# A change to a kernel

A Trainium2 kernel in Tile. Each change is traced through the code before it is run; then its result is given, and at the end why.

## The inputs

From the reference program:

~~~python
D_MODEL = 1024
BATCH = 1
SEQ = 256
DEPTH = 2
DEC_BATCH = 8
DEC_SEQ = 1
PAST_LEN = 256
PAGE_SIZE = 128
HEAD_DIM = 64
MIX_WIDTH = D_MODEL
A_HEADS = (MIX_WIDTH // 2) // HEAD_DIM
A_WIDTH = A_HEADS * HEAD_DIM
B_WIDTH = MIX_WIDTH - A_WIDTH
B_GROUPS = 4
B_GROUP_DIM = B_WIDTH // B_GROUPS
CHUNK = 128
MOBA_BLOCK = 256
MOBA_TOPK = 3
ROPE_THETA = 500000.0
ROPE_DIMS = HEAD_DIM // 4
C_HEADS = (MIX_WIDTH // 2) // HEAD_DIM
C_WIDTH = C_HEADS * HEAD_DIM
D_WIDTH = MIX_WIDTH - C_WIDTH
POOL_WINDOWS = (2, 4, 8, 16)
POOL_GROUPS = len(POOL_WINDOWS)
POOL_GROUP_DIM = D_WIDTH // POOL_GROUPS
POOL_STATE = max(POOL_WINDOWS) - 1
Q_BLOCK = 128
D_FF = ((8 * D_MODEL // 3 + 255) // 256) * 256
CONV_W = 3
EPS = 1e-6
kernel_name = "moba_gmlp_stickbreaking_pool_convffn_step"
~~~

The reference program's inputs, by name, type and shape:

~~~text
x_prompt: float32 [1, 256, 1024]
x_sample: float32 [8, 1, 1024]
cache_l0_kv: float32 [20, 128, 2, 8, 64]
cache_l1_kv: float32 [20, 128, 2, 8, 64]
page_table: int32 [8, 2]
state_l1_pool: float32 [8, 15, 512]
state_ffn_conv: float32 [2, 8, 2, 2816]
l0_norm: float32 [1024]
l0_w_in: float32 [1024, 2560]
l0_sgu_gain: float32 [512]
l0_sgu_w: float32 [4, 128, 128]
l0_sgu_b: float32 [4, 128]
l0_w_out: float32 [1024, 1024]
l1_norm: float32 [1024]
l1_w_in: float32 [1024, 2048]
l1_pool_w: float32 [4, 128, 128]
l1_pool_scale: float32 [512]
l1_w_out: float32 [1024, 1024]
ffn_norm: float32 [2, 1024]
ffn_w_gate: float32 [2, 1024, 2816]
ffn_w_up: float32 [2, 1024, 2816]
ffn_conv_w: float32 [2, 3, 2816]
ffn_conv_b: float32 [2, 2816]
ffn_w_down: float32 [2, 2816, 1024]
final_norm: float32 [1024]
~~~

## The kernel

This version passes the check below.

~~~python
from contextlib import ExitStack
import numpy as np
import concourse.bass as bass
import concourse.tile as tile
from concourse import mybir
from concourse._compat import with_exitstack
F32 = mybir.dt.float32
F32R = mybir.dt.float32r
BF16 = mybir.dt.bfloat16
I32 = mybir.dt.int32
AF = mybir.ActivationFunctionType
ALU = mybir.AluOpType
AX = mybir.AxisListType
PSUM = bass.MemoryType.PSUM
P = 128
D = 1024
KD = D // P
SEQ = 256
NS = 8
T = SEQ + NS
HD = 64
NH = 8
PAST = 256
PAGE = 128
NPG = PAST // PAGE
NPHYS = 20
DFF = 2816
NF = DFF // P
EPS = 1e-6
MMB = 4
KQ = 5
WARM = 12
YD = ((0, 1), (1, 3), (3, 5), (5, 7), (7, 8))
NEG = -1e30
SCALE = HD ** -0.5
POOLW = (2, 4, 8, 16)
NST = 15
def _split_order(ms, ks, group):
    half = len(ks) // 2
    out = []
    head, rest = ms[:group], ms[group:]
    for part in (ks[:half], ks[half:]):
        for m in head:
            out += [(m, k) for k in part]
    for m in rest:
        out += [(m, k) for k in ks]
    return out
def _phases():
    k8 = list(range(KD))
    in0 = [(n, t) for n in ("bv", "q", "k", "bu", "v") for t in range(4)]
    q0 = [(m, k) for k in range(KQ) for m in in0[:4]] + [(m, k) for m in in0[:4] for k in range(KQ, KD)]
    in1 = [(n, t) for n in ("u", "q", "k", "v") for t in range(4)]
    m8 = [("o", t) for t in range(8)]
    kb = [4, 5, 6, 7, 0, 1, 2, 3]
    ff = [(n, j) for j in range(NF) for n in ("g", "u")]
    kf = list(range(NF))
    ph = []
    for l, ins in enumerate((in0, in1)):
        ph.append((f"in{l}", _split_order(ins, k8, 4) if l else q0 + [(m, k) for m in in0[4:] for k in k8]))
        ph.append((f"out{l}", _split_order(m8, kb, 4)))
        ph.append((f"ff{l}", _split_order(ff, k8, 4)))
        ph.append((f"dn{l}", [(m, k) for m in m8 for k in kf]))
    return ph
_PHASES = _phases()
_NB = sum(len(o) for _, o in _PHASES)
C8 = 6
_CHUNKS = [8] * C8 + [16] * ((_NB - 8 * C8) // 16)
assert sum(_CHUNKS) == _NB
_COLS = {"in0": {"q": 0, "k": 4, "v": 8, "bu": 12, "bv": 16}, "in1": {"q": 0, "k": 4, "v": 8, "u": 12}}
def _pack_weights(w_in0, w_out0, w_in1, w_out1, gate, up, down):
    def blocks(w):
        kt, mt = w.shape[0] // P, w.shape[1] // P
        return w.reshape(kt, P, mt, P).transpose(2, 0, 1, 3).reshape(mt * kt, P, P), kt
    mats = {"in0": w_in0, "out0": w_out0, "in1": w_in1, "out1": w_out1}
    for l in range(2):
        mats[f"g{l}"], mats[f"u{l}"], mats[f"dn{l}"] = gate[l], up[l], down[l]
    base, kts, parts, n = {}, {}, [], 0
    for name, w in mats.items():
        b, kts[name] = blocks(w)
        base[name] = n
        parts.append(b)
        n += b.shape[0]
    allb = np.concatenate(parts)
    idx = []
    for ph, order in _PHASES:
        for (n_, t), k in order:
            if ph in _COLS:
                name, m = ph, _COLS[ph][n_] + t
            elif ph.startswith("ff"):
                name, m = n_ + ph[2], t
            else:
                name, m = ph, t
            idx.append(base[name] + m * kts[name] + k)
    out, o = [], 0
    for c in _CHUNKS:
        out.append(allb[np.array(idx[o:o + c])].transpose(1, 0, 2).reshape(-1))
        o += c
    return out
_FIRST = [((0, 2), (0, 1)), ((2, 4), (1, 2)), ((4, 8), (2, 3)), ((8, 12), (3, 4)), ((12, 16), (4, 5)), ((0, 0), (5, 8))]
def _first_cols(i):
    (b, e), (m, n) = _FIRST[i]
    return (KD if i == 0 else 0), (e - b) * P, (n - m) * T
def _pack_first(gain, x, chunks):
    w = np.concatenate([c.reshape(P, -1) for c in chunks[:2]], 1)
    rows = []
    for i, ((b, e), (m, n)) in enumerate(_FIRST):
        rows.append(np.concatenate(([gain] if i == 0 else []) + [w[:, b * P:e * P], x[:, m:n].reshape(P, -1)], 1).reshape(-1))
    return np.concatenate(rows)
_VEC = {}
def _vec_layout():
    o = 0
    for n, w in (("n1", 8), ("f0", 8), ("f1", 8), ("fin", 8), ("sg", 4), ("ps", 4),
                 ("cw", 2 * 3 * NF), ("cb", 2 * NF), ("w00", 4), ("b00", 4)):
        _VEC[n] = (o, w)
        o += w
    return o
_NVEC = _vec_layout()
_CST = {}
def _consts():
    f = np.float32
    parts = []
    def add(name, a):
        full = np.zeros((P, a.shape[1]), f)
        full[: a.shape[0]] = a
        _CST[name] = (sum(x.shape[1] for x in parts), a.shape[1])
        parts.append(full)
    half = 8
    inv = (f(500000.0) ** (-(np.arange(half, dtype=f) * f(2.0) / f(16)))).astype(f)
    pos = np.concatenate([np.arange(SEQ), np.full(NS, PAST)]).astype(f)
    ang = (pos[None, :] * inv[:, None]).astype(f)
    c, s = np.cos(ang.astype(np.float64)).astype(f), np.sin(ang.astype(np.float64)).astype(f)
    C, S = np.ones((P, T), f), np.zeros((P, T), f)
    for b in (0, 64):
        C[b:b + 8], C[b + 8:b + 16] = c, c
        S[b:b + 8], S[b + 8:b + 16] = -s, s
    r = np.arange(P)
    global _ROPE, _EDGE
    _EDGE = np.zeros((P, 384), f)
    _EDGE[r[1:], r[1:]], _EDGE[r, 2 * P + r] = 1, 1
    _ROPE = np.ascontiguousarray(np.concatenate([C, S], 1))
    add("ident", np.eye(P, dtype=f))
    add("m0", np.where(r[None, :] > r[:, None], f(NEG), f(0)).astype(f))
    g32, h32 = r // 32, r % 32
    used = (h32 < 2 * NS)[:, None]
    ts = np.arange(4 * NS)[None, :]
    add("sm", (used & (g32[:, None] == ts // NS) & (h32[:, None] // 2 == ts % NS)).astype(f))
    add("hs", (used & (h32[:, None] % 2 == r[None, :] // HD)).astype(f))
    add("icnt", np.concatenate([np.tile((f(1) / np.minimum(np.arange(16) + 1, w).astype(f))[None, :], (P, 1)) for w in POOLW], 1))
    return np.ascontiguousarray(np.concatenate(parts, 1))
_CST_ARR = _consts()
_INS = [
    ("w", ((_NB - 16) * P * P,)), ("xw", (P * (KD + 16 * P + KD * T),)), ("x", (P, KD * T)), ("vec", (P, _NVEC)), ("cst", _CST_ARR.shape), ("rope", (P, 2 * T)), ("edge", (P, 384)),
    ("kt0", (NPHYS, P, 512)), ("vp0", (NPHYS, P, 512)), ("kt1", (NPHYS, P, 512)), ("vp1", (NPHYS, P, 512)),
    ("cstate", (P, 2 * NF * 2 * NS)), ("pstate", (P, 4 * NS * 16)),
    ("sguw", (P, 512)), ("sgub", (P, 512)), ("poolw", (P, 512)),
]
_OUTS = [
    ("y", (KD, P, T)), ("k0", (P, 4, T)), ("v0", (P, 4, T)), ("bvn", (P, 4, NS)),
    ("k1", (P, 4, T)), ("v1", (P, 4, T)), ("poolp", (P, 4, NST)), ("pools", (P, 4, NS, 16)),
    ("cv0", (P, NF, 10)), ("cv1", (P, NF, 10)), ("cs0", (P, NF, NS)), ("cs1", (P, NF, NS)),
]
@with_exitstack
def tile_decoder_step(ctx: ExitStack, tc: tile.TileContext, a):
    nc = tc.nc
    v, s, g = nc.vector, nc.scalar, nc.gpsimd
    fixed = [False]
    class TensorE:
        @staticmethod
        def keep(i):
            return tc.keep_in_program_order(i) if fixed[0] else i
        def matmul(self, *x, **k):
            return self.keep(nc.tensor.matmul(*x, **k))
        def transpose(self, *x, **k):
            return self.keep(nc.tensor.transpose(*x, **k))
    pe = TensorE()
    con = ctx.enter_context(tc.tile_pool(name="con", bufs=1))
    rawp = ctx.enter_context(tc.tile_pool(name="rawp", bufs=3))
    wsp = ctx.enter_context(tc.tile_pool(name="wsp", bufs=4))
    up = ctx.enter_context(tc.tile_pool(name="up", bufs=24))
    pp = ctx.enter_context(tc.tile_pool(name="pp", bufs=4))
    sm = ctx.enter_context(tc.tile_pool(name="sm", bufs=3))
    psm = ctx.enter_context(tc.tile_pool(name="psm", bufs=MMB, space=PSUM))
    psa = ctx.enter_context(tc.tile_pool(name="psa", bufs=8 - MMB, space=PSUM))
    def f4(name, shape=(P, 4, T), dt=F32):
        return up.tile(list(shape), dt, tag="u", name=name)
    def mv(name):
        return [f4(f"{name}_{x}", dt=F32R) for x in "hl"]
    def hl(tiles, k):
        return tiles[k // 4][0][:, k % 4, :], tiles[k // 4][1][:, k % 4, :]
    def at(name):
        return psa.tile([P, 512], F32, tag="at", name=name)
    X = con.tile([P, KD, T], F32, name="X")
    VEC = con.tile([P, _NVEC], F32, name="VEC")
    CST = con.tile([P, _CST_ARR.shape[1]], F32, name="CST")
    PT = con.tile([1, NS * NPG], I32, name="PT")
    CSTATE = con.tile([P, 2, 2, NF, NS], F32, name="CSTATE")
    C0 = con.tile([P, 2, NF, NS], F32, name="C0")
    PALL = con.tile([P, 4, NS, 16], F32, name="PALL")
    def mmb(name):
        return psm.tile([P, 512], F32, tag="mm", name=name)
    def vec(n):
        o, w = _VEC[n]
        return VEC[:, o:o + w]
    def cst(n):
        o, w = _CST[n]
        return CST[:, o:o + w]
    chunk_of, off = {}, 0
    coff = []
    for ci, c in enumerate(_CHUNKS):
        coff.append(off)
        for t in range(off // 8, (off + c) // 8):
            chunk_of[t] = ci
        off += c
    NT = _NB // 8
    raws, splits = {}, {}
    def late(dst, src):
        tc.keep_in_program_order(nc.sync.dma_start(dst, src))
    def wtiles(tt):
        return [wsp.tile([P, 8 * P], F32R, tag=f"w{x}", name=f"w{x}{tt}") for x in "hl"]
    def raw(ci):
        if ci not in raws:
            n = _CHUNKS[ci] * P
            r = f4(f"raw{ci}", (P, n)) if ci < C8 else rawp.tile([P, n], F32, tag="raw", name=f"raw{ci}")
            o = (coff[ci] - 16) * P * P
            raws[ci] = r
            late(r, a["w"][o:o + P * n].rearrange("(p f) -> p f", p=P))
        return raws[ci]
    LOOK = 3
    pos = [0]
    def split(t):
        for tt in range(len(splits), min(t + (2 if t == 3 else LOOK), NT - 1) + 1):
            ci = chunk_of[tt]
            for c in range(ci, min(ci + 3, len(_CHUNKS))):
                raw(c)
            o = (tt * 8 - coff[ci]) * P
            src = raws[ci][:, o:o + 8 * P]
            h, l = splits[tt] = wtiles(tt)
            s.activation(h, src, AF.Copy)
            v.tensor_tensor(l, src, h.bitcast(F32), ALU.subtract)
        return splits[t]
    spare = (32, 40)
    def run(order, rhs, evac, hooks=None):
        hooks = sorted((hooks or {}).items())
        n = 0
        seen, left, ps = {}, {}, {}
        for m, k in order:
            left[m] = left.get(m, 0) + 1
        for m, k in order:
            i = pos[0]
            pos[0] += 1
            h, l = split(i // 8)
            c = (i % 8) * P
            if m not in ps:
                ps[m] = at(f"mm{i}") if i in spare else psm.tile([P, 512], F32, tag="mm", name=f"mm{i}")
                first = True
            else:
                first = False
            left[m] -= 1
            o = ps[m][:, :T]
            xh, xl = rhs(m, k)
            pe.matmul(o, h[:, c:c + P], xh, start=first, stop=False)
            pe.matmul(o, h[:, c:c + P], xl, start=False, stop=False)
            pe.matmul(o, l[:, c:c + P], xh, start=False, stop=left[m] == 0)
            if left[m] == 0:
                evac(m, o)
            n += 1
            while hooks and n >= round(8 * (hooks[0][0] + 1)):
                for f in hooks.pop(0)[1]:
                    f()
    orders = dict(_PHASES)
    regs = []
    def page_regs(n):
        for i in range(len(regs), len(regs) + n):
            regs.append(nc.sync.value_load(PT[0:1, i:i + 1], min_val=0, max_val=NPHYS - 1))
    CS = f4("ropecs", (P, 2, T))
    first, o = [], 0
    for i in range(len(_FIRST)):
        g_, w_, x_ = _first_cols(i)
        n = g_ + w_ + x_
        r = f4(f"xw{i}", (P, n))
        tc.keep_in_program_order((s if i in (1, 3) else nc.sync).dma_start(r, a["xw"][o:o + P * n].rearrange("(p f) -> p f", p=P)))
        o += P * n
        first.append((r[:, :g_], r[:, g_:g_ + w_], r[:, g_ + w_:].rearrange("p (m t) -> p m t", t=T)))
        if i == 4:
            raw(2)
    tc.keep_in_program_order(s.dma_start(PT, a["pt"]))
    for c in (3, 4):
        raw(c)
        page_regs(2)
    late(CS, a["rope"].rearrange("p (c t) -> p c t", c=2))
    raw(5)
    page_regs(4)
    late(CST, a["cst"])
    raw(6)
    page_regs(4)
    late(VEC, a["vec"])
    page_regs(4)
    GAIN = first[0][0]
    xin = [x[:, i, :] for _, _, x in first for i in range(x.shape[1])]
    tc.keep_in_program_order(s.preload_act_table_set("natural_log_exp_and_others"))
    warm = con.tile([P, 256], BF16, name="warm")
    tc.keep_in_program_order(v.memset(warm, 1.0))
    pw = at("warm")
    for i in range(WARM):
        tc.keep_in_program_order(pe.matmul(pw[:, :256], warm[:, :P], warm, start=i == 0, stop=i == WARM - 1))
    ident = cst("ident")
    ones = con.tile([P, P], F32, name="ones")
    v.memset(ones, 1.0)
    epst = con.tile([P, 1], F32, name="epst")
    v.memset(epst, EPS)
    def operand_tile(dst, m, src, gain, pin=False):
        h, l = dst[0][:, m % 4, :], dst[1][:, m % 4, :]
        i = s.activation(h, src, AF.Copy, scale=gain)
        j = v.scalar_tensor_tensor(l, src, gain, h.bitcast(F32), ALU.mult, ALU.subtract)
        if pin:
            tc.keep_in_program_order(i)
            tc.keep_in_program_order(j)
    class Norm:
        def __init__(self, name, two=False):
            self.name, self.two, self.last = name, two, []
            self.acc = None
        def add(self, m, src=None):
            q = sm.tile([P, T], F32, tag="sq", name=f"sq_{self.name}{m}")
            i = s.activation(q, X[:, m, :] if src is None else src, AF.Square)
            if src is not None:
                tc.keep_in_program_order(i)
            if m == KD - 1 and self.two:
                self.last.append(q)
            elif self.acc is None:
                self.acc = q
            elif m == 1:
                n = sm.tile([P, T], F32, tag="acc", name=f"acc_{self.name}", bufs=2)
                g.tensor_tensor(n, self.acc, q, ALU.add)
                self.acc = n
            else:
                g.tensor_tensor(self.acc, self.acc, q, ALU.add)
        def finish(self, pin=False):
            return rstd_of([self.acc] + self.last, 1.0 / D, self.name, pin)
    def rstd_of(parts, scale, name, pin=False, bank=None):
        p = (bank or at)(f"ns_{name}")
        for i, x in enumerate(parts):
            mm = pe.matmul(p[:, :T], ones, x, start=i == 0, stop=i == len(parts) - 1)
            if pin:
                tc.keep_in_program_order(mm)
        R = sm.tile([P, T], F32, tag="R", name=f"R_{name}", bufs=2)
        s.activation(R, p[:, :T], AF.Ln, bias=epst, scale=scale)
        last[0] = s.activation(R, R, AF.Exp, scale=-0.5)
        return R
    last = [None]
    def behind(i, j):
        tc.add_manual_dep(i.ins, j.ins.name, mybir.DependencyInfo(mybir.DependencyClass.NoSync, mybir.DependencyReason.DATA), reason="order")
    def halves(h, l, src):
        s.activation(h, src, AF.Copy)
        v.tensor_tensor(l, src, h.bitcast(F32), ALU.subtract)
    def page_list(cache, name):
        tiles, todo = [], []
        def load(i):
            if i % NPG == 0:
                tiles.append(f4(f"{name}_{i}", (P, NPG, 512)))
            late(tiles[i // NPG][:, i % NPG, :], cache[bass.ds(regs[i], 1), :, :].rearrange("o p f -> (o p) f"))
        return tiles, [lambda i=i: load(i) for i in range(NS * NPG)]
    def drip_of(todo, n):
        def f():
            for _ in range(min(n, len(todo))):
                todo.pop(0)()
        return f
    def sample_z(name):
        qz = f4(f"qz_{name}", (P, 4, NS, 32))
        g.memset(qz, 0.0)
        return qz
    def sample_q(qz, q4, copy):
        flat = qz.rearrange("p t s c -> p t (s c)")
        for c in range(2):
            b = 64 * c
            copy(flat[b:b + 64, :, c::34], q4[b:b + 64, :, SEQ:T])
        return qz
    def sample_score(ps, qz, kt, seqs):
        for sq in seqs:
            for t in range(4):
                pe.matmul(ps[32 * t:32 * t + 32, :PAST].rearrange("p (g k) -> p g k", g=NPG), qz[:, t, sq, :],
                          kt[sq][:, :, t * P:(t + 1) * P], start=sq == 0, stop=sq == NS - 1, skip_group_check=True)
    def to_pz(src, fn):
        for pg in range(NPG):
            s.activation(PZ[:, pg, :, 0:NH].rearrange("p s (t c) -> p t s c", c=2),
                         src[:, pg * P:(pg + 1) * P].rearrange("p (t x) -> p t x", x=32)[:, :, :2 * NS].rearrange("p t (s c) -> p t s c", c=2), fn)
    def sample_av(msk, pz, vtiles, gr, name):
        pv = at(f"pv_{name}{gr}")
        for pg in range(NPG):
            for j in range(4):
                sq = 4 * gr + j
                pe.matmul(pv[32 * j:32 * j + 32, :], pz[:, pg, sq, :], vtiles[sq][:, pg, :],
                          start=pg == 0, stop=pg == NPG - 1)
        s.activation(msk[:, gr], pv, AF.Copy)
    def sample_av_of(st, pz, vtiles, gr, name):
        return lambda: sample_av(st["msk"], pz, vtiles, gr, name)
    def sample_out(msk, name):
        out = []
        ps = [at(f"po_{name}{r}") for r in range(2)]
        for gr in range(2):
            for t in range(4):
                for r, po in enumerate(ps):
                    o, a0 = 4 * HF * gr + (HF - 2) * t, r * HF
                    pe.transpose(po[:, o:o + HF], msk[a0:a0 + HF, gr, t * P:(t + 1) * P], ident[a0:a0 + HF, a0:a0 + HF])
        for r, po in enumerate(ps):
            for c in range(2):
                out.append((64 * c, r, po[64 * c:64 * c + 64, c::32].rearrange("p (g t s) -> p g t s", g=2, t=4)))
        return out
    def of_half(x, r):
        return x.rearrange("p t (g r s) -> p g t r s", g=2, r=2)[:, :, :, r, :]
    PZ = con.tile([P, NPG, NS, 32], F32, name="PZ")
    g.memset(PZ, 0.0)
    qz0 = sample_z("l0")
    HF = P // 2
    def turn(blocks, name, bank=None):
        ps = [(bank or at)(f"{name}_{r}") for r in range(2)]
        for i, x in enumerate(blocks):
            for r, p in enumerate(ps):
                a0 = r * HF
                pe.transpose(p[:, i * HF:(i + 1) * HF], x[a0:a0 + HF, :], ident[a0:a0 + HF, a0:a0 + HF])
        return ps
    def v_turn(vt, src, ts, name, bank=None):
        n = len(ts)
        ps = turn([src[:, t, kb * P:(kb + 1) * P] for kb in range(2) for t in ts], f"vtp_{name}{ts[0]}", bank)
        for r, p in enumerate(ps):
            s.activation(vt.rearrange("p b (t r d) -> p b t r d", r=2, d=HF)[:, :, ts[0]:ts[0] + n, r, :],
                         p[:, :2 * n * HF].rearrange("p (b t d) -> p b t d", b=2, t=n), AF.Copy)
    def p_turn(dst, ws, name):
        ps = turn([w[:, i * P:(i + 1) * P] for w in ws for i in range(3)], name)
        for r, p in enumerate(ps):
            s.activation(dst.rearrange("p h (i r d) -> p (h i) r d", r=2, d=HF)[:, :, r, :],
                         p[:, :6 * HF].rearrange("p (x d) -> p x d", d=HF), AF.Copy)
    def av(pav, vt, w, h):
        o = pav[64 * (h % 2):64 * (h % 2) + 64, :SEQ]
        pe.matmul(o, vt[:, 0, h * HD:(h + 1) * HD], w[:, :SEQ], start=True, stop=False)
        pe.matmul(o[:, P:], vt[:, 1, h * HD:(h + 1) * HD], w[:, SEQ:], start=False, stop=True)
    def gelu_set():
        tc.keep_in_program_order(s.preload_act_table_set("gelu_apprx_tanh_and_others"))
    def sigmoid_set():
        tc.keep_in_program_order(s.preload_act_table_set("sigmoid_and_others"))
    def lnexp():
        tc.keep_in_program_order(s.preload_act_table_set("natural_log_exp_and_others"))
    class Hooks(dict):
        def at(self, n, f, *args):
            self.setdefault(n, []).append(lambda: f(*args))
    def conv_prep(l):
        cw = vec("cw")
        w = lambda i: cw[:, (l * 3 + i) * NF:(l * 3 + i + 1) * NF].unsqueeze(2).to_broadcast([P, NF, NS])
        t = sm.tile([P, NF, NS], F32, tag="cprep", name=f"cprep{l}", bufs=1)
        g.tensor_tensor(C0[:, l], CSTATE[:, l, 0], w(0), ALU.mult)
        g.tensor_tensor(t, CSTATE[:, l, 1], w(1), ALU.mult)
        g.tensor_tensor(C0[:, l], C0[:, l], t, ALU.add)
        nc.sync.dma_start(a[f"cs{l}"], CSTATE[:, l, 1])
    def ffn(l, xg, R, down_evac, hooks=None):
        cw, cb = vec("cw"), vec("cb")
        wc = lambda i, j: cw[:, (l * 3 + i) * NF + j:(l * 3 + i) * NF + j + 1]
        cvo = sm.tile([P, NF, 10], F32, tag="cvo", name=f"cvo{l}", bufs=1)
        act = [mv(f"a{l}_{i}") for i in range((NF + 3) // 4)]
        half = {}
        def evac(m, o):
            n, j = m
            if n == "g":
                wk = f4(f"wk{l}_{j}", (P, 2, T))
                C = wk[:, 0, :]
                G = wk[:, 1, :]
                v.tensor_tensor(G, o, R, ALU.mult)
                s.activation(C, G, AF.Identity, scale=wc(2, j), bias=cb[:, l * NF + j:l * NF + j + 1])
                v.scalar_tensor_tensor(C[:, 1:SEQ], G[:, 0:SEQ - 1], wc(1, j), C[:, 1:SEQ], ALU.mult, ALU.add)
                v.scalar_tensor_tensor(C[:, 2:SEQ], G[:, 0:SEQ - 2], wc(0, j), C[:, 2:SEQ], ALU.mult, ALU.add)
                v.tensor_tensor(C[:, SEQ:T], C[:, SEQ:T], C0[:, l, j, :], ALU.add)
                s.activation(cvo[:, j, :], G[:, SEQ - 2:T], AF.Copy)
                s.activation(C, C, AF.Gelu_apprx_tanh)
                half[j] = wk
            else:
                wk = half.pop(j)
                C, A = wk[:, 0, :], wk[:, 1, :]
                v.tensor_tensor(A, o, C, ALU.mult)
                halves(*hl(act, j), A)
        run(orders[f"ff{l}"], lambda m, k: hl(xg, k), evac)
        nc.sync.dma_start(a[f"cv{l}"], cvo)
        lnexp()
        run(orders[f"dn{l}"], lambda m, k: hl(act, k), down_evac, hooks)
    def residual(gain, name, operand=True, R=None):
        xg = [mv(f"xg_{name}{i}") for i in range(2)] if operand else None
        nrm = Norm(name, not operand)
        def evac(m, o):
            m = m[1]
            if R is not None:
                z = sm.tile([P, T], F32, tag="rz", name=f"z_{name}{m}", bufs=4)
                v.tensor_tensor(z, o, R, ALU.mult)
                o = z
            v.tensor_tensor(X[:, m, :], X[:, m, :], o, ALU.add)
            if operand:
                operand_tile(xg[m // 4], m, X[:, m, :], gain[:, m:m + 1])
            nrm.add(m)
            if not operand:
                s.activation(X[:, m, :], X[:, m, :], AF.Copy, scale=gain[:, m:m + 1])
        return xg, nrm, evac
    def pick(xg):
        return lambda m, k: hl(xg, k)
    def sub(ph, names):
        return [(m, k) for m, k in orders[ph] if m[0] in names]
    xg = [mv(f"xg_0{i}") for i in range(2)]
    nrm = Norm("n0", True)
    for tt in range(2):
        splits[tt] = wtiles(tt)
    def part(i, eng):
        (b, e), _ = _FIRST[i]
        h, l = [w[:, (b % 8) * P:(b % 8) * P + (e - b) * P] for w in splits[b // 8]]
        src = first[i][1]
        tc.keep_in_program_order(s.activation(h, src, AF.Copy) if eng is s else v.tensor_copy(h, src))
        return lambda: tc.keep_in_program_order(v.tensor_tensor(l, src, h.bitcast(F32), ALU.subtract))
    def whole(tt):
        h, l = splits[tt] = wtiles(tt)
        ci = chunk_of[tt]
        o = (tt * 8 - coff[ci]) * P
        src = raws[ci][:, o:o + 8 * P]
        tc.keep_in_program_order(s.activation(h, src, AF.Copy))
        tc.keep_in_program_order(v.tensor_tensor(l, src, h.bitcast(F32), ALU.subtract))
    low = part(0, v)
    operand_tile(xg[0], 0, xin[0], GAIN[:, 0:1], pin=True)
    low()
    for m in range(1, 5):
        part(m, s)()
        operand_tile(xg[m // 4], m, xin[m], GAIN[:, m:m + 1], pin=True)
        if m != 2:
            nrm.add((m - 1) // 2 if m < 4 else 2, xin[(m - 1) // 2 if m < 4 else 2])
    whole(2)
    for m in range(5, KD):
        operand_tile(xg[m // 4], m, xin[m], GAIN[:, m:m + 1], pin=True)
    for m in range(3, KD):
        nrm.add(m, xin[m])
        if m == 4:
            whole(3)
        elif m == 6:
            whole(4)
    rope = f4("rope")
    R0, held = [], []
    def norm0():
        R = nrm.finish(pin=True)
        R0.append(R)
        v.tensor_tensor(rope[:, 0, :], CS[:, 0, :], R, ALU.mult)
        v.scalar_tensor_tensor(rope[:, 2, :], CS[:, 1, :], SCALE, R, ALU.mult, ALU.mult)
        v.tensor_tensor(rope[:, 1, :], CS[:, 1, :], R, ALU.mult)
        for m, o in held:
            in0_evac(m, o)
    maskb0 = con.tile([P, 384], BF16, name="maskb0")
    identb = con.tile([P, P], BF16, name="identb")
    def two(x):
        return x.rearrange("p (b k) -> p b k", k=P)[:, 0:3:2, :]
    def masks():
        for b in (0, SEQ):
            tc.keep_in_program_order(s.activation(maskb0[:, b:b + P], cst("m0"), AF.Copy))
        tc.keep_in_program_order(s.activation(identb, ident, AF.Copy))
    q4, k4, v4 = f4("q4"), f4("k4"), f4("v4")
    bv4, bu4 = f4("bv4"), f4("bu4")
    shuf = [(i ^ 8) if i < 16 else i for i in range(32)]
    def in0_evac(m, o):
        n, t = m
        if not R0:
            held.append((m, o))
            return
        if n in "qk":
            d = (q4 if n == "q" else k4)[:, t, :]
            z = sm.tile([P, T], F32, tag="rz", name=f"rz_{n}{t}", bufs=4)
            v.stream_shuffle(z, o, shuf)
            if n == "q":
                v.scalar_tensor_tensor(d, o, SCALE, rope[:, 0, :], ALU.mult, ALU.mult)
            else:
                v.tensor_tensor(d, o, rope[:, 0, :], ALU.mult)
            v.tensor_tensor(z, z, rope[:, 2 if n == "q" else 1, :], ALU.mult)
            v.tensor_tensor(d, d, z, ALU.add)
        else:
            v.tensor_tensor({"v": v4, "bv": bv4, "bu": bu4}[n][:, t, :], o, R0[0], ALU.mult)
    ktiles, kload = page_list(a["kt0"], "K0")
    vtiles, vload = page_list(a["vp0"], "V0")
    st0 = {}
    vt = f4("vt0", (P, 2, 512))
    catA, catB = mv("catA0"), mv("catB0")
    def heads(t):
        return [(q4[b:b + 64, t, :], k4[b:b + 64, t, :]) for b in (0, 64)]
    def s_qk(t):
        pss, hd = [at(f"S0_{2 * t + i}") for i in range(2)], heads(t)
        for ps in pss:
            pe.matmul(two(ps), identb, two(maskb0), start=True, stop=False, skip_group_check=True)
        for ps, (qh, kh) in zip(pss, hd):
            tc.keep_in_program_order(pe.matmul(ps[:, 0:P], qh[:, 0:P], kh[:, 0:P], start=False, stop=False, skip_group_check=True))
        for ps, (qh, kh) in zip(pss, hd):
            tc.keep_in_program_order(pe.matmul(ps[:, P:384], qh[:, P:SEQ], kh[:, 0:SEQ], start=False, stop=True, skip_group_check=True))
        for i, ps in enumerate(pss):
            s_soft(2 * t + i, ps)
    def s_soft(h, ps):
        st = sm.tile([P, 4], F32, tag="st", name=f"st0_{h}")
        v.tensor_reduce(st[:, 0:1], ps[:, 0:P], AX.X, ALU.max, negate=True)
        v.tensor_reduce(st[:, 1:2], ps[:, P:384], AX.X, ALU.max, negate=True)
        pr = pp.tile([P, 384], F32, tag="p", name=f"p0_{h}")
        s.activation(pr[:, 0:P], ps[:, 0:P], AF.Exp, bias=st[:, 0:1], accum_out=st[:, 2:3])
        s.activation(pr[:, P:384], ps[:, P:384], AF.Exp, bias=st[:, 1:2], accum_out=st[:, 3:4])
        v.reciprocal(st[:, 2:4], st[:, 2:4])
        v.tensor_scalar(pr[:, 0:P], pr[:, 0:P], st[:, 2:3], None, ALU.mult)
        s.activation(pr[:, P:384], pr[:, P:384], AF.Copy, scale=st[:, 3:4])
        st0["p", h] = pr
    def s_tr(t):
        pT = st0["pT", t] = f4(f"pT0_{t}", (P, 2, 384))
        p_turn(pT, [st0.pop(("p", 2 * t + i)) for i in range(2)], f"pt0_{t}")
    def s_av(t):
        w = st0.pop(("pT", t))
        pav = at(f"pav0_{t}")
        for hh in range(2):
            av(pav, vt, w[:, hh, :], 2 * t + hh)
        halves(catA[0][:, t, :SEQ], catA[1][:, t, :SEQ], pav[:, :SEQ])
    L1 = PAST + 1
    def sm_soft():
        own = sm.tile([P, 4, 32], F32, tag="own", name="own", bufs=1)
        g.memset(own, 0.0)
        for c in range(2):
            b = 64 * c
            v.tensor_tensor(own[b:b + 64, :, c:2 * NS:2], q4[b:b + 64, :, SEQ:T], k4[b:b + 64, :, SEQ:T], ALU.mult)
        pS = st0["sc"]
        for t in range(4):
            pe.matmul(pS[32 * t:32 * t + 32, PAST:L1], own[:, t, :], ones[:, 0:1], start=True, stop=True, skip_group_check=True)
        st = sm.tile([P, 2], F32, tag="sts", name="sts", bufs=1)
        v.tensor_reduce(st[:, 0:1], pS[:, :L1], AX.X, ALU.max, negate=True)
        pr = pp.tile([P, L1], F32, tag="p", name="psamp")
        s.activation(pr, pS[:, :L1], AF.Exp, bias=st[:, 0:1], accum_out=st[:, 1:2])
        v.reciprocal(st[:, 1:2], st[:, 1:2])
        v.tensor_scalar(pr, pr, st[:, 1:2], None, ALU.mult)
        ow = sm.tile([P, 4 * NS], F32, tag="ow", name="ow", bufs=1)
        v.tensor_scalar(ow, cst("sm"), pr[:, PAST:L1], None, ALU.mult)
        st0["ps"], st0["ow"] = pr, ow
    def sm_tr():
        pr = st0["ps"]
        pP = mmb("pP")
        for pg in range(NPG):
            pe.transpose(pP[:, pg * P:(pg + 1) * P], pr[:, pg * P:(pg + 1) * P], ident)
        to_pz(pP, AF.Copy)
        pO = mmb("pO")
        pe.matmul(pO[:, :4 * NS], cst("hs"), st0["ow"], start=True, stop=True)
        ob = sm.tile([P, 4, NS], F32, tag="ob", name="ob", bufs=1)
        s.activation(ob, pO[:, :4 * NS].rearrange("p (t s) -> p t s", s=NS), AF.Copy)
        st0["ob"] = ob
        st0["msk"] = f4("msk0", (P, 2, 512))
    def sm_out():
        osam = sm.tile([P, 4, NS], F32, tag="osam", name="osam", bufs=1)
        v.tensor_tensor(osam, st0["ob"], v4[:, :, SEQ:T], ALU.mult)
        for b, r, po in sample_out(st0["msk"], "l0"):
            o = of_half(osam[b:b + 64], r)
            v.tensor_tensor(o, o, po, ALU.add)
        halves(catA[0][:, :, SEQ:T], catA[1][:, :, SEQ:T], osam)
    sguc = f4("sguc", (P, 2, 4, P))
    def sgu_load():
        late(sguc[:, 0], a["sguw"].rearrange("p (g t) -> p g t", t=P))
        late(sguc[:, 1], a["sgub"].rearrange("p (g t) -> p g t", t=P))
        tril = sm.tile([P, P], F32, tag="tril", name="tril", bufs=1)
        tc.keep_in_program_order(v.tensor_scalar(tril, cst("m0"), 0.0, None, ALU.is_lt))
        v.tensor_tensor(tril, tril, ident, ALU.add)
        g.tensor_tensor(sguc[:, 0], sguc[:, 0], tril.unsqueeze(1).to_broadcast([P, 4, P]), ALU.mult)
    def sum4(e, t4, name):
        acc = sm.tile([P, T], F32, tag="acc", name=name, bufs=2)
        tc.keep_in_program_order(e.tensor_tensor(acc, t4[:, 0, :], t4[:, 1, :], ALU.add))
        e.tensor_tensor(acc, acc, t4[:, 2, :], ALU.add)
        e.tensor_tensor(acc, acc, t4[:, 3, :], ALU.add)
        return acc
    SUM1, SUM2 = v, v
    def gm_first():
        gelu_set()
        tc.keep_in_program_order(s.activation(bv4, bv4, AF.Gelu_apprx_tanh))
        lnexp()
    def gm_mean():
        st0["acc"] = sum4(SUM1, bv4, "bsum")
    def gm_var():
        pmu = mmb("pmu")
        pe.matmul(pmu[:, :T], ones, st0["acc"], start=True, stop=True)
        mu = sm.tile([P, T], F32, tag="sq", name="mu")
        s.activation(mu, pmu[:, :T], AF.Copy, scale=1.0 / 512)
        v.tensor_tensor(bv4, bv4, mu.unsqueeze(1).to_broadcast([P, 4, T]), ALU.subtract)
        sq4 = f4("sq4")
        s.activation(sq4, bv4, AF.Square)
        st0["acc"] = sum4(SUM2, sq4, "bsq")
    def gm_norm():
        Rb = rstd_of([st0["acc"]], 1.0 / 512, "sgu", bank=mmb)
        for t in range(4):
            v.scalar_tensor_tensor(bv4[:, t, :], bv4[:, t, :], vec("sg")[:, t:t + 1], Rb, ALU.mult, ALU.mult)
        bvn = sm.tile([P, 4, NS], F32, tag="bvn", name="bvn", bufs=1)
        g.tensor_copy(bvn, bv4[:, :, SEQ:T])
        nc.sync.dma_start(a["bvn"], bvn)
        st0["vgt"] = f4("vgt", (P, 2, 512))
    def gm_tr():
        v_turn(st0["vgt"], bv4, range(4), "sgu", mmb)
    def gm_own():
        wide = lambda n: vec(n).unsqueeze(2).to_broadcast([P, 4, NS])
        bs = bv4[:, :, SEQ:T]
        g.tensor_tensor(bs, bs, wide("w00"), ALU.mult)
        g.tensor_tensor(bs, bs, wide("b00"), ALU.add)
    def gm_gate(t):
        pf = mmb(f"pf{t}")
        for c in range(2):
            pe.matmul(pf[:, c * P:(c + 1) * P], st0["vgt"][:, c, t * P:(t + 1) * P], sguc[:, 0, t, :], start=True, stop=True)
        v.tensor_tensor(bv4[:, t, :SEQ].rearrange("p (c t) -> p c t", c=2), pf[:, :SEQ].rearrange("p (c t) -> p c t", c=2),
                        sguc[:, 1, t, :].unsqueeze(1).to_broadcast([P, 2, P]), ALU.add)
        v.tensor_tensor(bu4[:, t, :], bu4[:, t, :], bv4[:, t, :], ALU.mult)
        halves(catB[0][:, t, :], catB[1][:, t, :], bu4[:, t, :])
    def gm_gelu():
        i = s.preload_act_table_set("gelu_apprx_tanh_and_others")
        tc.keep_in_program_order(i)
        behind(i, last[0])
        tc.keep_in_program_order(s.activation(bu4, bu4, AF.Gelu_apprx_tanh))
        lnexp()
    hk = Hooks()
    fixed[0] = True
    blk = lambda b, f, *x: hk.at(b / 8 - 1, f, *x)
    def sm_q():
        st0["qz"] = sample_q(qz0, q4, lambda o, i: s.activation(o, i, AF.Copy))
    def sm_score():
        st0["sc"] = at("sc0")
        sample_score(st0["sc"], st0["qz"], ktiles, range(NS))
    def late_x(m):
        late(X[:, m:m + 2, :], a["x"].rearrange("p (m t) -> p m t", t=T)[:, m:m + 2, :])
    for n in range(8):
        blk(24 + 8 * n, drip_of(kload, 2))
        blk(80 + 8 * n, drip_of(vload, 2))
    for m in range(0, KD, 2):
        blk(120 + 4 * m, late_x, m)
    blk(30, norm0)
    blk(40, masks)
    blk(44, gm_first)
    blk(72, sm_q)
    for t, b in enumerate((82, 95, 108, 121)):
        blk(b, s_qk, t)
    for t, b in enumerate((103, 116, 129, 142)):
        blk(b, s_tr, t)
    blk(96, sgu_load)
    blk(100, gm_mean)
    blk(108, gm_var)
    blk(131, sm_score)
    blk(131, sm_soft)
    blk(131, gm_gelu)
    blk(130, gm_norm)
    blk(140, sm_tr)
    blk(144, lambda: nc.sync.dma_start(a["k0"], k4))
    blk(150, gm_tr)
    blk(155, gm_own)
    for t in range(4):
        blk(155, gm_gate, t)
    blk(154, lambda: v_turn(vt, v4, range(0, 2), "v0"))
    for i, b in enumerate((157, 159)):
        blk(b, sample_av_of(st0, PZ, vtiles, i, "l0"))
    run(orders["in0"], pick(xg), in0_evac, hk)
    nc.sync.dma_start(a["v0"], v4)
    hk = Hooks()
    blk(3, lambda: v_turn(vt, v4, range(2, 4), "v0"))
    blk(4, sm_out)
    for t in range(4):
        blk(8, s_av, t)
    late(CSTATE, a["cstate"].rearrange("p (l i j s) -> p l i j s", l=2, i=2, j=NF))
    for l in range(2):
        conv_prep(l)
    xg, nrm, evac = residual(vec("f0"), "f0")
    run(orders["out0"], pick([catA, catB]), evac, hk)
    fixed[0] = False
    R = nrm.finish()
    gelu_set()
    xg1, nrm1, evac = residual(vec("n1"), "n1", R=R)
    ktiles, kload = page_list(a["kt1"], "K1")
    vtiles, vload = page_list(a["vp1"], "V1")
    hk = Hooks()
    for n in range(8):
        hk.at(n, drip_of(kload, 2))
    ffn(0, xg, R, evac, hk)
    late(PALL, a["pstate"].rearrange("p (g s i) -> p g s i", g=4, s=NS))
    xg = xg1
    q4, k4, v4 = f4("q4b"), f4("k4b"), f4("v4b")
    vt = f4("vt1", (P, 2, 512))
    catA, catB = mv("catA1"), mv("catB1")
    pw = f4("pw", (P, 4, P))
    late(pw, a["poolw"].rearrange("p (g d) -> p g d", d=P))
    plp = sm.tile([P, 4, NST], F32, tag="plp", name="plp", bufs=1)
    icnt = cst("icnt").rearrange("p (g i) -> p g i", g=4)
    st1 = {}
    qz1 = sample_z("l1")
    def norm1():
        nonlocal R
        R = nrm1.finish()
        sigmoid_set()
    edge = f4("edge", (P, 384))
    late(edge, a["edge"])
    keeps = [con.tile([P, 385], F32, name=f"keep{i}") for i in range(2)]
    for z in keeps:
        g.memset(z[:, P:P + 1], 0.0)
        g.memset(z[:, 384:385], 0.0)
    def stick(w, z, t):
        n, keep = 384, keeps[t % 2]
        for a0, a1 in ((1, P), (P + 1, n)):
            s.activation(keep[:, a0:a1], z[:, a0:a1], AF.Sigmoid, scale=-1.0)
        s.activation(w, z, AF.Sigmoid)
        v.tensor_tensor_scan(keep[:, 1:n][:, ::-1], keep[:, 1:n][:, ::-1], edge[:, 1:][:, ::-1], 0.0, ALU.mult, ALU.max)
        v.tensor_tensor(w, w, keep[:, 1:], ALU.mult)
    def stick_all(w, z):
        n = PAST
        keep = pp.tile([P, n], F32, tag="p", name="keep_s")
        s.activation(keep, z, AF.Sigmoid, scale=-1.0)
        s.activation(w, z, AF.Sigmoid)
        v.tensor_tensor_scan(keep[:, ::-1], keep[:, ::-1], edge[:, P:P + 1].to_broadcast([P, n]), 1.0, ALU.mult, ALU.max)
        v.tensor_tensor(w[:, :n - 1], w[:, :n - 1], keep[:, 1:], ALU.mult)
    def z_qk(t):
        pss = [at(f"Z1_{2 * t + i}") for i in range(2)]
        hd = [(q4[b:b + 64, t, :], k4[b:b + 64, t, :]) for b in (0, 64)]
        for ps, (qh, kh) in zip(pss, hd):
            pe.matmul(ps[:, 0:P], qh[:, 0:P], kh[:, 0:P], start=True, stop=False, skip_group_check=True)
        for ps, (qh, kh) in zip(pss, hd):
            pe.matmul(ps[:, P:384], qh[:, P:SEQ], kh[:, 0:SEQ], start=False, stop=True, skip_group_check=True)
        for i, ps in enumerate(pss):
            w = st1["w", 2 * t + i] = pp.tile([P, 384], F32, tag="p", name=f"w1_{2 * t + i}")
            stick(w, ps[:, :384], 2 * t + i)
        if t == 3:
            lnexp()
    def z_tr(t):
        pT = st1["pT", t] = f4(f"pT1_{t}", (P, 2, 384))
        p_turn(pT, [st1.pop(("w", 2 * t + hh)) for hh in range(2)], f"pt1_{t}")
    def z_av(t):
        pav, pT = at(f"pav1_{t}"), st1.pop(("pT", t))
        for hh in range(2):
            av(pav, vt, pT[:, hh, :], 2 * t + hh)
        halves(catA[0][:, t, :SEQ], catA[1][:, t, :SEQ], pav[:, :SEQ])
    def zs_score():
        ps = at("sc1")
        sample_score(ps, sample_q(qz1, q4, v.tensor_copy), ktiles, range(NS))
        w = st1["zs"] = pp.tile([P, PAST], F32, tag="p", name="zs")
        stick_all(w, ps[:, :PAST])
    def zs_tr():
        pP = mmb("pP1")
        for pg in range(NPG):
            pe.transpose(pP[:, pg * P:(pg + 1) * P], st1["zs"][:, pg * P:(pg + 1) * P], ident)
        to_pz(pP, AF.Copy)
        st1["msk"] = f4("msk1", (P, 2, 512))
    def zs_out():
        osam = sm.tile([P, 4, NS], F32, tag="osam", name="osam1", bufs=1)
        for b, r, po in sample_out(st1["msk"], "l1"):
            v.tensor_copy(of_half(osam[b:b + 64], r), po)
        halves(catA[0][:, :, SEQ:T], catA[1][:, :, SEQ:T], osam)
    PW = 16
    U, A, B = [f4(f"pool{x}", (P, 4, PW + SEQ)) for x in "uab"]
    for z in (U, A, B):
        g.memset(z[:, :, 0:PW], 0.0)
    pl = f4("pl")
    def pool_in(t, o):
        v.tensor_tensor(U[:, t, PW:], o[:, :SEQ], R[:, :SEQ], ALU.mult)
        v.tensor_tensor(PALL[:, t, :, NST], o[:, SEQ:T], R[:, SEQ:T], ALU.mult)
    def pool_sum():
        g.tensor_copy(plp, U[:, :, PW + SEQ - NST:])
        src = U
        for t, W in enumerate(POOLW):
            d = A if t % 2 == 0 else B
            v.tensor_tensor(d[:, t:, PW:], src[:, t:, PW:], src[:, t:, PW - W // 2:PW + SEQ - W // 2], ALU.add)
            src = d
            v.scalar_tensor_tensor(pl[:, t, :SEQ], src[:, t, PW:], 1.0 / W, U[:, t, PW:], ALU.mult, ALU.subtract)
            hd = sm.tile([P, 16], F32, tag="hd", name=f"hd{t}", bufs=2)
            v.tensor_tensor(hd[:, :W], src[:, t, PW:PW + W], icnt[:, t, :W], ALU.mult)
            v.tensor_tensor(pl[:, t, :W], hd[:, :W], U[:, t, PW:PW + W], ALU.subtract)
            ss = sm.tile([P, NS], F32, tag="ss", name=f"ss{t}", bufs=2)
            v.tensor_reduce(ss, PALL[:, t, :, 16 - W:16], AX.X, ALU.add)
            v.scalar_tensor_tensor(pl[:, t, SEQ:T], ss, 1.0 / W, PALL[:, t, :, NST], ALU.mult, ALU.subtract)
    def pool_mix(t):
        pm = mmb(f"pm{t}")
        pe.matmul(pm[:, :T], pw[:, t, :], pl[:, t, :], start=True, stop=True)
        hh, ll = catB[0][:, t, :], catB[1][:, t, :]
        gs = vec("ps")[:, t:t + 1]
        s.activation(hh, pm[:, :T], AF.Copy, scale=gs)
        v.scalar_tensor_tensor(ll, pm[:, :T], gs, hh.bitcast(F32), ALU.mult, ALU.subtract)
    def in1_evac(m, o):
        n, t = m
        if n == "q":
            v.scalar_tensor_tensor(q4[:, t, :], o, SCALE, R, ALU.mult, ALU.mult)
        elif n == "u":
            pool_in(t, o)
        else:
            v.tensor_tensor((k4 if n == "k" else v4)[:, t, :], o, R, ALU.mult)
    hk = Hooks()
    fixed[0] = True
    blk = lambda b, f, *x: hk.at(b / 8 - 1, f, *x)
    blk(12, norm1)
    blk(33, pool_sum)
    for n in range(8):
        blk(40 + 8 * n, drip_of(vload, 2))
    blk(72, zs_score)
    blk(82, zs_tr)
    for t, b in enumerate((80, 93, 105, 117)):
        blk(b, z_qk, t)
    for t, b in enumerate((91, 104, 116)):
        blk(b, z_tr, t)
    blk(84, late, a["poolp"], plp)
    blk(84, late, a["pools"], PALL)
    blk(112, late, a["k1"], k4)
    for i, b in enumerate((62, 66, 70, 76)):
        blk(b, pool_mix, i)
    blk(118, lambda: v_turn(vt, v4, range(0, 2), "v1", mmb))
    for i, b in enumerate((100, 108)):
        blk(b, sample_av_of(st1, PZ, vtiles, i, "l1"))
    run(orders["in1"], pick(xg), in1_evac, hk)
    hk = Hooks()
    blk(1, zs_out)
    blk(2, z_tr, 3)
    blk(6, lambda: v_turn(vt, v4, range(2, 4), "v1"))
    for t in range(4):
        blk(9, z_av, t)
    blk(12, late, a["v1"], v4)
    xg, nrm, evac = residual(vec("f1"), "f1")
    run(orders["out1"], pick([catA, catB]), evac, hk)
    fixed[0] = False
    R = nrm.finish()
    gelu_set()
    _, nrm, evac = residual(vec("fin"), "fin", operand=False, R=R)
    ffn(1, xg, R, evac)
    R = nrm.finish()
    for i, (m, e) in enumerate(YD):
        x = X[:, m:e, :]
        v.tensor_tensor(x, x, R.unsqueeze(1).to_broadcast([P, e - m, T]), ALU.mult)
        (s if i % 2 else nc.sync).dma_start(a["y"][m:e].rearrange("m p t -> p m t"), x)
def _lay(inp):
    f = {n: np.asarray(x) for n, x in inp.items()}
    x = np.concatenate([f["x_prompt"].reshape(SEQ, D), f["x_sample"].reshape(NS, D)])
    col = lambda w: w.reshape(-1, P).T
    kt = lambda c: c[:, :, 0].reshape(NPHYS, P, 4, P).transpose(0, 3, 2, 1).reshape(NPHYS, P, 512)
    vecs = {"n1": col(f["l1_norm"]), "f0": col(f["ffn_norm"][0]), "f1": col(f["ffn_norm"][1]),
            "fin": col(f["final_norm"]), "sg": col(f["l0_sgu_gain"]), "ps": col(f["l1_pool_scale"]),
            "cw": col(f["ffn_conv_w"].reshape(-1)), "cb": col(f["ffn_conv_b"].reshape(-1)),
            "w00": np.tile(f["l0_sgu_w"][:, 0, 0][None, :], (P, 1)), "b00": np.tile(f["l0_sgu_b"][:, 0][None, :], (P, 1))}
    ws = _pack_weights(f["l0_w_in"], f["l0_w_out"], f["l1_w_in"], f["l1_w_out"], f["ffn_w_gate"], f["ffn_w_up"], f["ffn_w_down"])
    xt = x.T.reshape(KD, P, T).transpose(1, 0, 2)
    return {
        "w": np.concatenate(ws[2:]),
        "xw": _pack_first(col(f["l0_norm"]), xt, ws),
        "x": xt.reshape(P, KD * T),
        "vec": np.concatenate([vecs[n] for n in _VEC], 1),
        "cst": _CST_ARR,
        "rope": _ROPE,
        "edge": _EDGE,
        "kt0": kt(f["cache_l0_kv"]), "vp0": f["cache_l0_kv"][:, :, 1].reshape(NPHYS, P, 512),
        "kt1": kt(f["cache_l1_kv"]), "vp1": f["cache_l1_kv"][:, :, 1].reshape(NPHYS, P, 512),
        "pt": f["page_table"].reshape(1, NS * NPG),
        "cstate": f["state_ffn_conv"].reshape(2, NS, 2, NF, P).transpose(4, 0, 2, 3, 1).reshape(P, -1),
        "pstate": np.pad(f["state_l1_pool"].reshape(NS, NST, 4, P).transpose(3, 2, 0, 1), ((0, 0), (0, 0), (0, 0), (0, 1))).reshape(P, -1),
        "sguw": f["l0_sgu_w"].transpose(2, 0, 1).reshape(P, 512),
        "sgub": np.tile(f["l0_sgu_b"].reshape(1, 512), (P, 1)),
        "poolw": f["l1_pool_w"].transpose(1, 0, 2).reshape(P, 512),
    }
def kernel(**inputs):
    import concourse.bacc as _bacc
    from concourse.bass_utils import run_bass_kernel_spmd as _run
    nc = _bacc.Bacc("TRN2", target_bir_lowering=False, num_devices=1)
    lay = _lay(inputs)
    arrays, aps = {}, {}
    for n, arr in lay.items():
        arr = np.ascontiguousarray(arr)
        arrays["in_" + n] = arr
        aps[n] = nc.dram_tensor("in_" + n, arr.shape, mybir.dt.from_np(arr.dtype), kind="ExternalInput").ap()
    for n, shape in _OUTS:
        aps[n] = nc.dram_tensor("out_" + n, shape, F32, kind="ExternalOutput").ap()
    with tile.TileContext(nc, schedule_with_timeline_sim=True) as tc:
        tile_decoder_step(tc, aps)
    r = _run(nc, [arrays], core_ids=[0])
    o = {n: np.asarray(r.results[0]["out_" + n]) for n, _ in _OUTS}
    y = o["y"].transpose(2, 0, 1).reshape(T, D)
    def kv(k, w):
        st = np.stack([o[k].transpose(2, 1, 0).reshape(T, NH, HD), o[w].transpose(2, 1, 0).reshape(T, NH, HD)], 1)
        return st[None, :SEQ], st[SEQ:, None]
    kv0p, kv0s = kv("k0", "v0")
    kv1p, kv1s = kv("k1", "v1")
    bvn = o["bvn"].transpose(2, 1, 0).reshape(NS, 1, 512)
    poolp = o["poolp"].transpose(2, 1, 0).reshape(1, NST, 512)
    pools = o["pools"][..., 1:].transpose(2, 3, 1, 0).reshape(NS, NST, 512)
    cvp, cvs = [], []
    for l in range(2):
        cv = o[f"cv{l}"].transpose(2, 1, 0).reshape(10, DFF)
        cs = o[f"cs{l}"].transpose(2, 1, 0).reshape(NS, DFF)
        cvp.append(cv[None, 0:2])
        cvs.append(np.stack([cs, cv[2:10]], 1))
    out = (y[None, :SEQ], y[SEQ:, None], kv0p, kv0s, bvn, kv1p, kv1s, poolp, pools, np.stack(cvp), np.stack(cvs))
    return tuple(np.ascontiguousarray(z) for z in out)
~~~

## The check

Each version is built for the chip and then run in the instruction-level simulator with its race detector on. The run must end, and the outputs must be finite and agree with the reference within bounds. A version can fail by a data race, a semaphore race, a deadlock, NaN or inf, wrong values, a read of memory that it has not written, or a refusal by the build. The simulator fills memory that was never written with NaN and refuses most reads of bytes that still belong to an earlier tile. Tile gives a tile its slot at its first write; tiles of one tag take their slots in the order in which the code first writes them, while other ready work may be reordered; a deadlock over slots is found when the kernel is built.

## Change 1, to the kernel above

~~~diff
--- before.py
+++ after.py
@@ -418,6 +418,11 @@
                 a0 = r * HF
                 pe.transpose(p[:, i * HF:(i + 1) * HF], x[a0:a0 + HF, :], ident[a0:a0 + HF, a0:a0 + HF])
         return ps
+    def v_pair(vt, src, t, name, bank=None):
+        p = (bank or at)(f"vtp_{name}{t}")
+        for kb in range(2):
+            pe.transpose(p[:, kb * P:(kb + 1) * P], src[:, kb * P:(kb + 1) * P], ident)
+        s.activation(vt[:, :, t * P:(t + 1) * P], p[:, :2 * P].rearrange("p (b d) -> p b d", b=2), AF.Copy)
     def v_turn(vt, src, ts, name, bank=None):
         n = len(ts)
         ps = turn([src[:, t, kb * P:(kb + 1) * P] for kb in range(2) for t in ts], f"vtp_{name}{ts[0]}", bank)
@@ -726,7 +731,7 @@
     blk(72, sm_q)
     for t, b in enumerate((82, 95, 108, 121)):
         blk(b, s_qk, t)
-    for t, b in enumerate((103, 116, 129, 142)):
+    for t, b in enumerate((108, 121, 144, 144)):
         blk(b, s_tr, t)
     blk(96, sgu_load)
     blk(100, gm_mean)
@@ -741,14 +746,15 @@
     blk(155, gm_own)
     for t in range(4):
         blk(155, gm_gate, t)
-    blk(154, lambda: v_turn(vt, v4, range(0, 2), "v0"))
+    for t, b in enumerate((146, 154)):
+        blk(b, lambda t=t: v_pair(vt, v4[:, t, :], t, "v0"))
     for i, b in enumerate((157, 159)):
         blk(b, sample_av_of(st0, PZ, vtiles, i, "l0"))
     run(orders["in0"], pick(xg), in0_evac, hk)
     nc.sync.dma_start(a["v0"], v4)
     hk = Hooks()
-    blk(3, lambda: v_turn(vt, v4, range(2, 4), "v0"))
     blk(4, sm_out)
+    blk(4, lambda: v_turn(vt, v4, range(2, 4), "v0"))
     for t in range(4):
         blk(8, s_av, t)
     late(CSTATE, a["cstate"].rearrange("p (l i j s) -> p l i j s", l=2, i=2, j=NF))
@@ -885,21 +891,22 @@
     blk(82, zs_tr)
     for t, b in enumerate((80, 93, 105, 117)):
         blk(b, z_qk, t)
-    for t, b in enumerate((91, 104, 116)):
+    for t, b in enumerate((93, 105, 117)):
         blk(b, z_tr, t)
     blk(84, late, a["poolp"], plp)
     blk(84, late, a["pools"], PALL)
     blk(112, late, a["k1"], k4)
     for i, b in enumerate((62, 66, 70, 76)):
         blk(b, pool_mix, i)
-    blk(118, lambda: v_turn(vt, v4, range(0, 2), "v1", mmb))
+    blk(117, lambda: v_turn(vt, v4, range(0, 2), "v1", mmb))
+    blk(126, lambda: v_pair(vt, v4[:, 2, :], 2, "v1", mmb))
     for i, b in enumerate((100, 108)):
         blk(b, sample_av_of(st1, PZ, vtiles, i, "l1"))
     run(orders["in1"], pick(xg), in1_evac, hk)
     hk = Hooks()
-    blk(1, zs_out)
+    blk(2, zs_out)
     blk(2, z_tr, 3)
-    blk(6, lambda: v_turn(vt, v4, range(2, 4), "v1"))
+    blk(6, lambda: v_pair(vt, v4[:, 3, :], 3, "v1"))
     for t in range(4):
         blk(9, z_av, t)
     blk(12, late, a["v1"], v4)
~~~

### Trace

1. The hunks, in order.
- `v_pair` is new: one bank from `bank or at`, two full 128x128 transposes against `ident`, and one ScalarE copy into `vt[:, :, t * P:(t + 1) * P]`.
- `s_tr` of layer 0 moves from blocks 103, 116, 129, 142 to 108, 121, 144, 144. It touches tag "p" (pool `pp`, `bufs=4`), tag "at" (4 banks) and the `pT0_*` tiles of tag "u".
- `v_turn` of tiles 0 and 1 at 154 becomes `v_pair` at 146 and 154 (tag "at").
- In `out0`, `v_turn` of tiles 2, 3 moves from 3 to 4, now after `sm_out`.
- `z_tr` moves from 91, 104, 116 to 93, 105, 117 (tags "p", "at").
- `v_turn` for "v1" goes from 118 to 117; a `v_pair` of tile 2 is added at 126 on `mmb`.
- In `out1`, `zs_out` goes from 1 to 2, and `v_turn` of 2, 3 becomes `v_pair` of tile 3.

2. `v_pair` operands. `src` is `v4[:, t, :]`, 128 x 264, and `src[:, kb * P:(kb + 1) * P]` is 128 x 128. The transpose writes 128 fp32 columns per `kb`, 256 columns in all, or 1 KiB of one 2 KiB bank. An fp32 transpose to PSUM is legal, and ScalarE may read PSUM. Each output row is a token, and column d is the channel within tile `t`. The old code put channel `r * 64 + d` at the same place through two banks. `vt[:, :, t*128:...]` is 128 x 2 x 128, the shape of the rearranged bank. The values match.

3. Is `v4` written before it is read? In `in0` the order of m is bv, q, k, bu, v, eight blocks each, so v0 ends at block 136, v1 at 144, v2 at 152, v3 at 160. `v_pair` of tile 0 runs at 146 and that of tile 1 at 154. Both follow `in0_evac` of that tile in the code. In `in1` the v tiles end at 104, 112, 120, 128; `v_turn` of 0, 1 at 117 and `v_pair` of 2 at 126 come after their evacuations, and tile 3 is read in `out1`. This closes.

4. Order of hooks sharing a block. `hk.at` appends to a list per key, and `run` calls the list in order. The `s_qk` loop stands above the `s_tr` loop, so at 108 the calls are `s_qk(2)`, `s_tr(0)`, `gm_var`; at 121 they are `s_qk(3)`, `s_tr(1)`. At 144 they are `s_tr(2)`, `s_tr(3)`, then the store of `k4`.

5. Does block 108 stall? `s_qk(0)` at 82 fills "p" with p0_0, p0_1, and `s_qk(1)` at 95 with p0_2, p0_3. All four slots are held. `s_qk(2)` needs p0_4, first written by the `AF.Exp` on ScalarE. That write waits for the transposes of `s_tr(0)`, the readers of p0_0. On TensorE those transposes follow only the score matmuls of `s_qk(2)`, which write banks and read no "p" tile. The "at" banks: S0_4, S0_5 take two; pt0_0_0, pt0_0_1 take the two that S0_2, S0_3 leave, and the Exps of heads 2 and 3 already had slots. So the transposes proceed, p0_0 and p0_1 are freed, and the Exps run. Tight, but no cycle.

6. Block 121 by the same count. S0_6, S0_7 need banks of heads 4, 5, released by Exps that step 5 lets run. pt0_1 needs the banks of pt0_0, released by ScalarE copies. `s_tr(1)` then frees p0_2, p0_3, and p0_6, p0_7 take them. After 121 the four slots of "p" hold p0_4, p0_5, p0_6, p0_7. The readers that end them are `s_tr(2)` and `s_tr(3)`.

7. Who asks for "p" next? Block 131 runs `sm_score`, `sm_soft`, `gm_gelu`. `sm_soft` has `pr = pp.tile([P, L1], F32, tag="p", name="psamp")`, the ninth tile of the tag, first written by `s.activation(pr, pS[:, :L1], AF.Exp, ...)`. With the old positions, `s_tr(2)` at 129 stood before it and freed two slots. Now `s_tr(2)` stands at 144. So the write of psamp waits for the last read of one of p0_4 to p0_7, that is, for transposes called at 144.

8. Can those transposes go ahead of what needs psamp? Block 140 calls `sm_tr`, which does `pe.transpose(pP[:, pg * P:(pg + 1) * P], pr[:, ...], ident)` with `pr = st0["ps"]`, psamp. Key 140/8-1 = 16.5 sorts before 144/8-1 = 17, so `sm_tr` is traced first. `pe.transpose` passes through `tc.keep_in_program_order(i) if fixed[0] else i`, and `fixed[0] = True` is set before this `run`. Both sets of transposes are therefore held in code order on TensorE: those of `sm_tr` first, those of `s_tr(2)` after.

9. The cycle. Transposes of `sm_tr` need psamp written; psamp's Exp needs a slot of "p"; the slot needs the transposes of `s_tr(2)` or `s_tr(3)`; these stand behind `sm_tr` on the pinned TensorE order. Could another slot open? The tag is used in this phase only by the eight heads' `pr` and psamp, and `bufs=4`. Could another engine release p0_4 early? `s_soft` writes and normalises it, but its last reader is `p_turn`. Could the scheduler pull `s_tr(2)` forward? That is possible only for unpinned work, and these are pinned. The cycle closes on every schedule.

10. Remaining places. In `in1`, zs and keep_s take two slots at 72, w1_0 and w1_1 two at 80. keep_s ends on VectorE and zs ends with `zs_tr` at 82, so w1_2, w1_3 at 93 have slots. `z_tr(0)` at 93 frees two for `z_qk(2)` at 105, and `z_tr(1)` at 105 two for `z_qk(3)` at 117. No other tile of the tag intervenes, so this phase does not jam. In `out0`, `sm_out` takes two banks and `v_turn` two, both evacuated without waiting on later TensorE work, and `s_av` at 8 follows both fillings of `vt`. In `out1`, `v_pair` of tile 3 at 6 precedes `z_av` at 9.

11. Weighing. The data paths of `v_pair` hold. The slot cycle around psamp is certain and appears when slots are given out, before any value is computed. The forecast is a deadlock, found at the build: TensorE's pinned transposes of `sm_tr` wait for psamp, which waits for transposes pinned behind them.

Verdict before the run: it deadlocks (chance of passing: 3 in 100).

### Result

The version deadlocked.

~~~text
DeadlockException: Deadlock detected!
Tile psamp_1177 (needed by I-1178, InstActivation from kernel.py::629) is waiting for a slot of tag 'p' of pool 'pp' (bufs=4); all of that tag's slots are held by p0_4_935, p0_5_944, p0_6_1049, p0_7_1058.
Tile wh21_1284 (needed by I-1286, InstActivation from kernel.py::238) is waiting for a slot of tag 'wh' of pool 'wsp' (bufs=4); all of that tag's slots are held by wh17_994, wh18_1030, wh19_1107, wh20_1208.
Tile raw16_1338 (needed by I-1339, InstDMACopy from kernel.py::217) is waiting for a slot of tag 'raw' of pool 'rawp' (bufs=3); all of that tag's slots are held by raw13_905, raw14_1028, raw15_1206.
If the tiles on a line above must be live at the same time, raise bufs= for their tag or give some of them another tag.
  line 965, in kernel: with tile.TileContext(nc, schedule_with_timeline_sim=True) as tc:
~~~

## Trying a fix

Step 9 of the trace holds: `psamp_1177` finds all four `p` slots with `p0_4_935`, `p0_5_944`, `p0_6_1049`, `p0_7_1058`, as steps 6 to 8 order them. The waits of `wh21_1284` and `raw16_1338` likely follow from the stalled TensorE. The third hook position needs mending, since `s_tr(2)` must precede `sm_tr`.

~~~diff
--- before.py
+++ after.py
@@ -732,5 +732,5 @@
     for t, b in enumerate((82, 95, 108, 121)):
         blk(b, s_qk, t)
-    for t, b in enumerate((108, 121, 144, 144)):
+    for t, b in enumerate((108, 121, 129, 144)):
         blk(b, s_tr, t)
     blk(96, sgu_load)
~~~

At 129 `s_tr(2)` reads p0_4 and p0_5 before `sm_soft` asks for psamp at 131 and before `sm_tr` at 140, so one slot serves psamp and the pinned order has no cycle. Its two `at` banks come from S0_6 and S0_7, whose Exps have slots after `s_tr(1)`; sc0 can follow pt0_1. The remaining risk is the 24 slots of `u` with vt0 written earlier, at 146, or a hidden fault in `in1`. Passing is likely. Chance of passing: 87 in 100.

The patched version passed the check.

The run confirms that, with `s_tr(2)` at 129, the build orders the kernel and its outputs agree with the reference; the patched version was not run on a chip. The patch cures the fault for the check. It gives up the later place of `s_tr(2)` alone; the other hunks stay, but no run tested them singly, so none is proven alone. The printed lines show no second place to mend. The try's "`s_tr(2)` must precede `sm_tr`" is too strict: by the code, `s_tr(3)` ahead of `sm_tr` would also free a slot for psamp, though no run tested that order.

## Why change 1 failed

A tile's slot returns only after its last use, and where every instruction on an engine is pinned in program order, as on TensorE in this phase, a reader cannot pass an earlier instruction on the same engine. The pin comes from `TensorE.keep`, which applies because `fixed[0]` is true in this phase. Before the change, the third `s_tr` hook stood ahead of both `sm_soft` and `sm_tr`, so slots came free in time.

On a chip. The build stops while the instructions are being ordered, so no program exists and nothing reaches a chip.

The trace in hindsight. Steps 7 to 9 decided it, and they hold. The message confirms their slot part; the pinned TensorE order comes from the code.

Step 4 is false in a list: "at 144 they are `s_tr(2)`, `s_tr(3)`, then the store of `k4`". `blk(120 + 4 * m, late_x, m)` with m = 6 also lands on 144 and was added earlier, so `late_x(6)` comes first; this leaves the cycle unchanged.

Step 10 is false in "both fillings of `vt`": layer 0 has three, `v_pair` at 146 and 154 and `v_turn` in `out0`. `s_av` at 8 still follows all three.

The patched version keeps `v_pair` as it was and passes, which supports step 2's finding that the values match.

To carry over. When a hook that ends a tile's life is moved later among instructions pinned in program order, count the tag's live tiles at each first write in between, and check whether the release now stands behind a pinned instruction that needs, directly or through others, the tile that waits.
